# A change to a kernel

A Trainium2 kernel in Tile. Each change is traced through the code before it is run; then its result is given, and at the end why.

## The inputs

From the reference program:

~~~python
D_MODEL = 1024
BATCH = 1
SEQ = 1024
DEPTH = 1
N_META = 16
BLOCK = 128
N_PAD = BLOCK - N_META
SB_HEADS = 8
SB_HEAD_DIM = 64
SB_WIDTH = SB_HEADS * SB_HEAD_DIM
SSM_HEADS = 16
SSM_HEAD_DIM = 64
SSM_WIDTH = SSM_HEADS * SSM_HEAD_DIM
SSM_GROUPS = 2
SSM_STATE = 128
CONV_K = 4
CONV_CH = SSM_WIDTH + 2 * SSM_GROUPS * SSM_STATE
MLA_HEADS = 8
Q_LORA = 384
KV_LORA = 256
QK_NOPE = 64
QK_ROPE = 32
V_HEAD = 64
MLA_WIDTH = MLA_HEADS * V_HEAD
ROPE_BASE = 10000.0
MIX_WIDTH = SB_WIDTH + SSM_WIDTH + MLA_WIDTH
D_FF = -(-8 * D_MODEL // (3 * 256)) * 256
IN_SPLITS = (SB_WIDTH, SB_WIDTH, SB_WIDTH, SSM_WIDTH, CONV_CH, SSM_HEADS, Q_LORA, KV_LORA, QK_ROPE)
IN_DIM = 3 * SB_WIDTH + SSM_WIDTH + CONV_CH + SSM_HEADS + Q_LORA + KV_LORA + QK_ROPE
EPS = 1e-6
kernel_name = "hymba_sb_ssd_mla_hybrid"
F32 = jnp.float32
_drawn_inputs = setup_inputs
def setup_inputs(seed: int = 0) -> dict:
    key = jax.random.key(seed)
    ks = jax.random.split(key, 24)
    def dense(k, shape, fan_in):
        return jax.random.normal(k, shape, F32) * fan_in ** -0.5
    def gain(k, shape):
        return 1.0 + 0.02 * jax.random.normal(k, shape, F32)
    dt0 = jnp.exp(jax.random.uniform(ks[6], (DEPTH, SSM_HEADS), F32, math.log(1e-3), math.log(1e-1)))
    return {
        "x": jax.random.normal(ks[0], (BATCH, SEQ, D_MODEL), F32),
        "meta_tokens": jax.random.normal(ks[1], (N_META, D_MODEL), F32),
        "mix_norm_g": gain(ks[2], (DEPTH, D_MODEL)),
        "w_in": dense(ks[3], (DEPTH, D_MODEL, IN_DIM), D_MODEL),
        "conv_w": dense(ks[4], (DEPTH, CONV_K, CONV_CH), CONV_K),
        "conv_b": 0.02 * jax.random.normal(ks[5], (DEPTH, CONV_CH), F32),
        "dt_bias": dt0 + jnp.log(-jnp.expm1(-dt0)),
        "a_log": jnp.log(jax.random.uniform(ks[7], (DEPTH, SSM_HEADS), F32, 1.0, 16.0)),
        "d_skip": gain(ks[8], (DEPTH, SSM_HEADS)),
        "ssm_norm_g": gain(ks[9], (DEPTH, SSM_WIDTH)),
        "q_norm_g": gain(ks[10], (DEPTH, Q_LORA)),
        "w_uq": dense(ks[11], (DEPTH, Q_LORA, MLA_HEADS * (QK_NOPE + QK_ROPE)), Q_LORA),
        "kv_norm_g": gain(ks[12], (DEPTH, KV_LORA)),
        "w_ukv": dense(ks[13], (DEPTH, KV_LORA, MLA_HEADS * (QK_NOPE + V_HEAD)), KV_LORA),
        "w_out": dense(ks[14], (DEPTH, MIX_WIDTH, D_MODEL), MIX_WIDTH),
        "ffn_norm_g": gain(ks[15], (DEPTH, D_MODEL)),
        "w_gate": dense(ks[16], (DEPTH, D_MODEL, D_FF), D_MODEL),
        "w_up": dense(ks[17], (DEPTH, D_MODEL, D_FF), D_MODEL),
        "w_down": dense(ks[18], (DEPTH, D_FF, D_MODEL), D_FF),
        "final_norm_g": gain(ks[19], (D_MODEL,)),
    }
def setup_inputs(seed=0):
    import zlib
    import numpy as np
    out = dict(_drawn_inputs(seed))
    spreads = {}
    factors = {'mix_norm_g': 2.806,
     'conv_b': 3.101,
     'd_skip': 64.0,
     'ssm_norm_g': 15.896,
     'q_norm_g': 8.0,
     'kv_norm_g': 8.0,
     'ffn_norm_g': 4.675,
     'final_norm_g': 8.068}
    for name, (base, spread) in spreads.items():
        noise = np.random.default_rng([zlib.crc32(name.encode()), seed]).standard_normal(out[name].shape)
        drawn = base * np.exp(spread * noise) if base else spread * noise
        out[name] = __import__('jax').numpy.asarray(drawn.astype(out[name].dtype))
    for name, factor in factors.items():
        out[name] = (out[name] * factor).astype(out[name].dtype)
    return out
~~~

## The kernel

This version passes the check below. Parts that the changes do not touch are left out, as marked.

~~~python
import math
from contextlib import ExitStack
import numpy as np
import concourse.bass as bass
import concourse.tile as tile
from concourse import mybir
from concourse.masks import make_identity
from concourse._compat import with_exitstack
F32 = mybir.dt.float32
F32R = mybir.dt.float32r
BF16 = mybir.dt.bfloat16
AF = mybir.ActivationFunctionType
ALU = mybir.AluOpType
AX = mybir.AxisListType
PSUM = bass.MemoryType.PSUM
DRAM = bass.MemoryType.DRAM
D = 1024
KT = D // 128
SEQ = 1024
META = 16
T = SEQ + META
NQ = SEQ // 128
SB_HEADS = 8
MLA_HEADS = 8
SSM_HEADS = 16
CONV_CH = 1536
NCONV = CONV_CH // 128
Q_LORA = 384
KV_LORA = 256
D_FF = 2816
NF = D_FF // 128
NPLAIN = 2
EPS = 1e-6
NEG = -1e30
# ... lines 35 to 40 stand in the diff
    if n <= 512:
        return [(0, n)]
    blocks = i + 1
    if n <= 1024 and blocks <= 7:
        first = (blocks + 1) // 2 if blocks < 7 else 3
        a = 16 + 128 * first
        return [(0, a), (a, n - a)]
    a = 16 + 128 * 2
    return [(0, a), (a, 384), (a + 384, 384)]
@with_exitstack
def tile_hybrid_block(ctx: ExitStack, tc: tile.TileContext, a: dict):
    nc = tc.nc
    act, dve, pool, pe, sp = nc.scalar, nc.vector, nc.gpsimd, nc.tensor, nc.sync
    PE, DVE, ACT, SP = (getattr(mybir.EngineType, e) for e in ("PE", "DVE", "Activation", "SP"))
    def last_on(engine):
        return next(i for i in reversed(nc.cur_bb.bb.instructions) if i.engine == engine)
    def f32(ap):
        return ap.bitcast(F32)
    dram = ctx.enter_context(tc.tile_pool(name="dram", bufs=1, space=DRAM))
    const = ctx.enter_context(tc.tile_pool(name="const", bufs=1))
    wa = ctx.enter_context(tc.tile_pool(name="wa", bufs=2))
    s_vsb = dram.tile([T + 1, 512], F32, name="s_vsb")
    s_osbh = dram.tile([4, 128, SEQ], F32, name="s_osbh")
    s_osbl = dram.tile([4, 128, SEQ], F32, name="s_osbl")
    s_omla = dram.tile([4, 128, SEQ], F32, name="s_omla")
    s_ossm = dram.tile([8, 128, SEQ], F32, name="s_ossm")
    s_h = dram.tile([8, 128, SEQ], F32, name="s_h")
    s_hops = dram.tile([NF // 2, 8, 128, 512], F32, name="s_hops")
    s_w2 = dram.tile([NF // 2, 128, 512], F32, name="s_w2")
    s_hid = dram.tile([2 * NPLAIN, 128, SEQ], F32, name="s_hid")
    s_y = dram.tile([8, 128, SEQ], F32, name="s_y")
    s_xs = dram.tile([NCONV, 128, T], F32, name="s_xs")
    s_ckv = dram.tile([2, 128, T], F32, name="s_ckv")
    s_cq = dram.tile([3, 128, SEQ], F32, name="s_cq")
    s_kr = dram.tile([64, T], F32, name="s_kr")
    s_krot = dram.tile([32, T], F32, name="s_krot")
    s_kn = dram.tile([4, 128, T], F32, name="s_kn")
    s_qn = dram.tile([4, 128, SEQ], F32, name="s_qn")
    s_qr = dram.tile([2, 128, SEQ], F32, name="s_qr")
# ... lines 80 to 85 stand in the diff
    act.copy(identr, scratch[:, 0:128])
    ident = f32(identr)
    ones = const.tile([128, 128], F32, name="ones")
    dve.memset(ones, 1.0)
    halfcol = const.tile([128, 1], F32, name="halfcol")
    dve.memset(halfcol, 0.5)
    mhalf = const.tile([128, 9], F32, name="mhalf")
    dve.memset(mhalf, -0.5)
    sb_mask = const.tile([128, T], F32, name="sb_mask")
    mla_mask = const.tile([128, 512], F32, name="mla_mask")
    for m, base, fill in ((sb_mask, -1, 1.0), (mla_mask, 0, NEG)):
        pool.memset(m, 0.0)
        last = m[:, m.shape[1] - 128 :]
        pool.affine_select(
            out=last, in_=last, pattern=[[-1, 128]], compare_op=ALU.is_ge, fill=fill,
            base=base, channel_multiplier=1,
        )
    gmix = const.tile([128, KT], F32, name="gmix")
    sp.dma_start(gmix, a["gmix"])
    def load_w(src, cols=1024, wp=None, make=None):
        wp = wp or wa
        raw = wp.tile([128, 1024], F32, tag="wraw", bufs=1, name="wraw")
        sp.dma_start(raw[:, :cols], src)
        hi = make("whi") if make else wp.tile([128, 1024], F32R, tag="whi", name="whi")
        act.copy(hi[:, :cols], raw[:, :cols])
        lo = make("wlo") if make else wp.tile([128, 1024], F32R, tag="wlo", name="wlo")
        pool.tensor_tensor(lo[:, :cols], raw[:, :cols], f32(hi[:, :cols]), op=ALU.subtract)
        return hi, lo
    def dense_fm(dpool, w, nkt, m, mov, chunks, evac):
        hi, lo = w
        for c0, n in chunks:
            ps = dpool.tile([128, 512], F32, tag="d", name="d_ps")
            for kt in range(nkt):
                mh, ml = mov(kt, c0, n)
                wh = hi[:, kt * m : (kt + 1) * m]
                wl = lo[:, kt * m : (kt + 1) * m]
                pe.matmul(ps[:m, :n], wh, mh, start=(kt == 0), stop=False)
                pe.matmul(ps[:m, :n], wl, mh, start=False, stop=False)
                pe.matmul(ps[:m, :n], wh, ml, start=False, stop=(kt == nkt - 1))
            with tc.high_priority(offset=1000):
                evac(ps, c0, n)
    def token_rstd(cols, ps, squares, blocks, width, bufs=1):
        for e, (t0, w) in enumerate(blocks):
            for i, sq in enumerate(squares):
# ... lines 130 to 133 left out
        r = cols.tile([128, nb], F32, tag=f"rc{nb}", bufs=bufs, name="rc")
        e0 = 0
        if blocks[0][1] < 128:
            w = blocks[0][1]
            dve.memset(r[:, 0:1], 1.0)
            dve.tensor_scalar(r[:w, 0:1], ps[:w, 0:1], 1.0 / width, EPS, ALU.mult, ALU.add)
            e0 = 1
        dve.tensor_scalar(r[:, e0:nb], ps[:, e0:nb], 1.0 / width, EPS, ALU.mult, ALU.add)
        pool.tensor_tensor(r, r, mhalf[:, :nb], op=ALU.pow)
        return r
    def spread(row, r, blocks, t0):
        for e, (b0, w) in enumerate(blocks):
# ... lines 146 to 148 left out
    dpool = ctx.enter_context(tc.tile_pool(name="dpsum", bufs=2, space=PSUM))
    tp_st = ExitStack()
    tp = tp_st.enter_context(tc.tile_pool(name="tp", bufs=2, space=PSUM))
    def bank():
        return dpool.tile([128, 512], F32, tag="d", name="d_ps")
    hn_stack = ExitStack()
    ctx_sb = ExitStack()
    keep = hn_stack.enter_context(tc.tile_pool(name="keep", bufs=1))
# ... lines 157 to 159 left out
    fl = hn_stack.enter_context(tc.tile_pool(name="fl", bufs=2))
    def fill_tile(tag, name):
        return fl.tile([128, 388 if tag == "craw" else 384], F32, tag=tag, name=name)
    hnp = hn_stack.enter_context(tc.tile_pool(name="hnp", bufs=1))
# ... lines 164 to 166 left out
    p0 = p0_st.enter_context(tc.tile_pool(name="p0", bufs=1))
    ps0 = p0_st.enter_context(tc.tile_pool(name="ps0", bufs=1, space=PSUM))
    sbq = ctx_sb.enter_context(tc.tile_pool(name="sbq", bufs=4, side="right", reuse_waits="tile"))
    sbv = ctx_sb.enter_context(tc.tile_pool(name="sbv", bufs=2, side="right", reuse_waits="tile"))
    xT = p0.tile([128, KT, T], F32, name="xT")
    raws = [sbq.tile([128, 1024], F32, tag=tag, name="raw") for tag in ("KS", "KS", "K", "K")]
    sqs = [sbq.tile([128, 1024], F32, tag="Q", name="sqs") for _ in range(2)]
    def value_tile(name):
        return sbv.tile([128, 2304], F32R, tag="V", name=name)
    def load_x(i, pairs=range(0, KT, 2)):
        c = slice(CH_ALL[i][0], sum(CH_ALL[i]))
        for k in pairs:
            sp.dma_start(xT[:, k : k + 2, c], a["xT"][k : k + 2, :, c].rearrange("k p t -> p k t"))
    def first_weight(raw, src, hi, lo, engines, first_hi=None):
        m = 1024 // len(engines)
        for j, eng in enumerate(engines):
            c = slice(m * j, m * (j + 1))
            sp.dma_start(raw[:, c], src[:, c])
            if first_hi is dve and j == 0:
                dve.tensor_copy(hi[:, c], raw[:, c])
            else:
                act.copy(hi[:, c], raw[:, c])
            eng.tensor_tensor(lo[:, c], raw[:, c], f32(hi[:, c]), op=ALU.subtract)
        return hi, lo
    def first_operands(i):
        c = slice(CH_ALL[i][0], sum(CH_ALL[i]))
        for k in range(KT):
            g = gmix[:, k : k + 1]
            act.activation(HH[k][:, c], xT[:, k, c], AF.Identity, scale=g)
            dve.scalar_tensor_tensor(HL[k][:, c], xT[:, k, c], g, f32(HH[k][:, c]), ALU.mult, ALU.subtract)
    def chunk_squares(i):
        c0, n = CH_ALL[i]
# ... lines 199 to 204 left out
        for k in range(KT):
            x = xT[:, k, c0 : c0 + n]
            act.activation(squares[k], x, AF.Square)
            if k > 0:
                dve.tensor_tensor(acc, acc, squares[k], op=ALU.add)
        return acc
    def chunk_rstd(i, acc):
# ... lines 212 to 214 left out
        with tc.high_priority(offset=200):
# ... lines 216 to 219 left out
            act.copy(row[:, :n], rrow[:, :n])
        return r, row
    def normalise(i, row):
        c0, n = CH_ALL[i]
        c = slice(c0, c0 + n)
        for k in range(KT):
            hn = xT[:, k, c]
            dve.scalar_tensor_tensor(hn, hn, gmix[:, k : k + 1], row[:, :n], ALU.mult, ALU.mult)
            act.copy(HH[k][:, c], hn)
            (pool if k % 2 else dve).tensor_tensor(HL[k][:, c], hn, f32(HH[k][:, c]), op=ALU.subtract)
# ... lines 230 to 233 left out
    def hn_mov(kt, c0, n):
        return HH[kt][:, c0 : c0 + n], HL[kt][:, c0 : c0 + n]
    def hn_real(kt, c0, n):
        return HH[kt][:, META + c0 : META + c0 + n], HL[kt][:, META + c0 : META + c0 + n]
    def meta_tiles(work):
        tiles = [work.tile([128, 256], F32R, tag=f"pm{e}", bufs=1, name="pm") for e in range(2)]
# ... lines 240 to 242 left out
    def weighted_values(tp, pvp, work, j, rows, V, hh, dram_out, pm, base=None):
# ... lines 244 to 252 left out
        def split(pt, n):
            nb = 4 if work is not sbb else 2
            ph = work.tile([128, 512], F32R, tag="ph", bufs=nb, name="ph")
            pl = work.tile([128, 512], F32R, tag="pl", bufs=nb, name="pl")
            act.copy(ph[:, :n], pt[:, :n])
            dve.tensor_tensor(pl[:, :n], pt[:, :n], f32(ph[:, :n]), op=ALU.subtract)
            return ph, pl
        pt = tp.tile([128, 512], F32, tag="tp", name="ptm")
        pe.transpose(pt[:META, 0:128], pe_odd[:, 0:META], ident)
        pe.transpose(pt[:META, 128:256], pe_even[:, 0:META], ident)
# ... lines 263 to 265 left out
        for g in range(j + 1):
            last = g == j
            pt = tp.tile([128, 512], F32, tag="tp", name="ptg")
            for e in range(2):
                k0 = META + 128 * (2 * g + e)
# ... lines 271 to 277 left out
        half = work.tile([64, 256], F32, tag="half", bufs=1, name="half")
# ... lines 279 to 315 left out
    def load_values(work, src, p, stage):
        cols = slice(128 * p, 128 * (p + 1))
        V = values_tile(work)
        for b0, parts in value_parts():
            raw = stage.tile([128, 5, 2, 64], F32, tag="vst", bufs=1, name="vst")
            for rows, bs in parts:
                dst = slice(b0 + bs.start, b0 + bs.stop)
# ... lines 323 to 327 left out
    def load_value_steps(work, stage, p):
        cols = slice(128 * p, 128 * (p + 1))
        V = values_tile(work)
        last = work.tile([128, 2, NQ], F32, tag="vlast", name="vlast")
        for half in (slice(0, 64), slice(64, 128)):
            for h in range(2):
                c0 = 128 * p + 64 * h
                src = s_vsb[META + 128 :: 128, c0 : c0 + 64].rearrange("b d -> d b")
                sp.dma_start(last[half, h], src)
        for b0, parts in value_parts():
            raw = stage.tile([128, 5, 2, 64], F32, tag="vst", bufs=1, name="vst")
            prev = stage.tile([128, 5, 2, 64], F32, tag="vsp", bufs=1, name="vsp")
            for rows, bs in parts:
                t0, _ = BLOCKS[b0 + bs.start]
                nb, n = bs.stop - bs.start, rows.stop - rows.start
                for dst, r0 in ((raw, 1 + t0), (prev, t0)):
                    src = s_vsb[r0 : r0 + nb * n, cols].rearrange("(b p) (h d) -> p b h d", p=n, h=2)
# ... lines 345 to 373 left out
        act.activation(d1, d1, AF.Exp, scale=-1.0)
# ... lines 375 to 389 left out
    def running_sums(d1):
# ... lines 391 to 403 left out
        for i, (t0, n) in enumerate(CH_ALL):
# ... lines 405 to 411 left out
            src = acs[:, n - 128 * nb : n].rearrange("h (b t) -> h b t", b=nb)
            sp.dma_start(s_sum[3 * i + 3 - nb : 3 * i + 3].rearrange("b h t -> h b t"), src)
    def conv_unit(u):
        lead = 4
        def evac(ps, t0, m):
# ... lines 417 to 422 left out
            for k in range(3):
                back = 3 - k
                skip = max(0, back - (c0 - t0))
# ... lines 426 to 510 left out
        def k_evac(ps, c0, n, row=None):
# ... lines 512 to 518 left out
        def q_evac(ps, c0, n, row=None):
# ... lines 520 to 527 left out
        return [wa.tile([128, 1024], F32R, tag=tag, name=name) for tag in ("whi", "wlo")]
# ... lines 529 to 533 left out
    first = chunk_squares(0)
# ... lines 535 to 553 left out
        c0, n = CH_ALL[i]
# ... lines 555 to 582 left out
    with ctx_sb as st:
        sbb = st.enter_context(tc.tile_pool(name="sbb", bufs=2, side="right", reuse_waits="tile"))
        sc = st.enter_context(tc.tile_pool(name="sc1", bufs=3, space=PSUM, reuse_waits="tile"))
        pvp = st.enter_context(tc.tile_pool(name="pv1", bufs=1, space=PSUM, reuse_waits="tile"))
# ... lines 587 to 624 left out
    def spread_row(row, r, blocks, chunks, scale=1.0):
        for c0, m in chunks:
# ... lines 627 to 632 left out
    ga = ctx.enter_context(tc.tile_pool(name="ga", bufs=1, side="right", reuse_waits="tile"))
    grow = ga.tile([128, T], F32, name="grow")
    with ExitStack() as st:
        la = st.enter_context(tc.tile_pool(name="la", bufs=1, side="right", reuse_waits="tile"))
        p2_st = ExitStack()
        p2 = p2_st.enter_context(tc.tile_pool(name="p2", bufs=2, side="right", reuse_waits="tile"))
        yps = st.enter_context(tc.tile_pool(name="yps", bufs=4, space=PSUM, reuse_waits="tile"))
# ... lines 640 to 644 left out
        def ssd_chunk(c):
# ... lines 646 to 651 left out
            X = p2.tile([128, D], F32, tag="X", name="X")
# ... lines 653 to 668 left out
            for g in range(2):
# ... lines 670 to 673 left out
                L = p2.tile([128, 8, 128], F32, tag="L", name="L")
# ... lines 675 to 688 left out
                if c > 0:
# ... lines 690 to 696 left out
                    def place(h):
                        return yd[64 * (h % 2) : 64 * (h % 2) + 64, 128 * (h // 2) : 128 * (h // 2 + 1)]
                if c < 8:
# ... lines 700 to 704 left out
                    else:
# ... lines 706 to 708 left out
                        dve.tensor_tensor(S[g], S[g], sps, op=ALU.add)
                if c > 0:
                    for h0 in range(0, 8, 2):
                        for h in (h0, h0 + 1):
                            pe.matmul(place(h), old[:, 64 * h : 64 * (h + 1)], ea[:, h, :], start=True, stop=False)
                        for h in (h0, h0 + 1):
                            hh = 8 * g + h
                            pe.matmul(place(h), X[:, hh * 64 : (hh + 1) * 64], L[:, h, :], start=False, stop=True)
                    for j in range(4):
                        x = xs[:, 4 * g + j]
                        dve.scalar_tensor_tensor(
                            x, x, dsk[:, 4 * g + j : 4 * g + j + 1], yd[:, 128 * j : 128 * (j + 1)], ALU.mult, ALU.add
# ... lines 721 to 734 left out
        def latent(src, nt, n, gain, r, blocks, chunks, scale=1.0):
            H, L = [], []
            for u in range(nt):
                raw = row_tile("lraw")
                sp.dma_start(raw[:, :n], src[u])
                hi = la.tile([128, T], F32R, tag="lat", bufs=6, name="lhi")
                lo = la.tile([128, T], F32R, tag="lat", bufs=6, name="llo")
                act.activation(hi[:, :n], raw[:, :n], AF.Copy, scale=gain[:, u : u + 1])
                dve.scalar_tensor_tensor(
                    lo[:, :n], raw[:, :n], gain[:, u : u + 1], f32(hi[:, :n]), ALU.mult, ALU.subtract
                )
                H.append(hi)
                L.append(lo)
            row = la.tile([128, T], F32, tag="lrow", bufs=1, name="lrow")
            spread_row(row, r, blocks, chunks, scale)
            return (lambda kt, c0, m: (H[kt][:, c0 : c0 + m], L[kt][:, c0 : c0 + m])), row
        def scaled_unit(w, nkt, mov, chunks, n, row, dst):
# ... lines 752 to 755 left out
            sp.dma_start(dst, t[:, :n])
# ... lines 757 to 761 left out
        dve.tensor_tensor(kx[0:32], kx[0:32], ky[0:32], op=ALU.add)
        sp.dma_start(s_krot, kx[0:32])
        ck_mov, ck_row = latent(s_ckv, 2, T, gkv, ck_r, BLOCKS, CH_ALL)
        wv = load_w(a["w_v"])
        for b, (t0, w) in enumerate(BLOCKS):
            ps = bank()
            for kt in range(2):
                ch, cl = ck_mov(kt, t0, w)
                ws = slice(512 * kt, 512 * kt + 512)
                pe.matmul(ps[:w], ch, wv[0][:, ws], start=(kt == 0), stop=False)
                pe.matmul(ps[:w], cl, wv[0][:, ws], start=False, stop=False)
                pe.matmul(ps[:w], ch, wv[1][:, ws], start=False, stop=(kt == 1))
            t = row_tile("vtok")
            act.activation(t[:w, :512], ps[:w], AF.Copy, scale=ck_r[:w, b : b + 1])
            act.dma_start(s_v[b, :w], t[:w, :512])
        wk = load_w(a["w_ukv"])
        for p in range(4):
            scaled_unit([x[:, 256 * p : 256 * (p + 1)] for x in wk], 2, ck_mov, CH_ALL, T, ck_row, s_kn[p])
        cq_mov, cq_row = latent(s_cq, 3, SEQ, gq, cq_r, real, CH_REAL, 1.0 / math.sqrt(96.0))
        ct, sn = row_tile("ct"), row_tile("sn")
        sp.dma_start(ct[:, :SEQ], a["q_cos"])
        sp.dma_start(sn[:, :SEQ], a["q_sin"])
        for t in (ct, sn):
            pool.tensor_tensor(t[:, :SEQ], t[:, :SEQ], cq_row[:, :SEQ], op=ALU.mult)
        for p in range(4):
            if p % 2 == 0:
                wq = load_w(a["w_uq"][p // 2], 768)
            scaled_unit([x[:, 384 * (p % 2) : 384 * (p % 2 + 1)] for x in wq], 3, cq_mov, CH_REAL, SEQ, cq_row, s_qn[p])
        wq = load_w(a["w_uq"][2], 768)
        w1, w2 = ([x[:, 384 * e : 384 * (e + 1)] for x in wq] for e in range(2))
        rot = [row_tile("rot") for _ in range(2)]
        for c0, n in CH_SHORT:
            c = slice(c0, c0 + n)
            banks = []
            dense_fm(dpool, w1, 3, 128, cq_mov, [(c0, n)], lambda ps, *_: banks.append(ps))
            dense_fm(dpool, w2, 3, 128, cq_mov, [(c0, n)], lambda ps, *_: banks.append(ps))
            for half, (op, ta, tb) in enumerate(((ALU.subtract, ct, sn), (ALU.add, sn, ct))):
                t = fill_tile("cacc", "rope")
                dve.tensor_tensor(rot[half][:, c], banks[0][:, :n], ta[:, c], op=ALU.mult)
                dve.tensor_tensor(t[:, :n], banks[1][:, :n], tb[:, c], op=ALU.mult)
                dve.tensor_tensor(rot[half][:, c], rot[half][:, c], t[:, :n], op=op)
        for half in range(2):
            sp.dma_start(s_qr[half], rot[half][:, :SEQ])
    def h_tile(name, dt=F32):
        return hp.tile([128, SEQ], dt, tag="h", name=name)
    def hid_tile(name, dt=F32R):
        return hid.tile([128, SEQ], dt, tag="hid", name=name)
    def h_tile(name, dt=F32):
        return hp.tile([128, SEQ], dt, tag="h", name=name)
    with ExitStack() as st:
        ml = st.enter_context(tc.tile_pool(name="ml", bufs=2, side="right", reuse_waits="tile"))
        mr = st.enter_context(tc.tile_pool(name="mr", bufs=2, side="right", reuse_waits="tile"))
        sc = st.enter_context(tc.tile_pool(name="sc4", bufs=3, space=PSUM, reuse_waits="tile"))
        pvp = st.enter_context(tc.tile_pool(name="pv4", bufs=1, space=PSUM, reuse_waits="tile"))
        def mla_load(h):
            p, hr = h // 2, slice(64 * (h % 2), 64 * (h % 2) + 64)
            out = []
            for cols, parts in (
                (SEQ, [(s_qn[p, hr], 0, 64), (s_qr[0, 16 * h : 16 * h + 16], 64, 80), (s_qr[1, 16 * h : 16 * h + 16], 80, 96)]),
                (T, [(s_kn[p, hr], 0, 64), (s_krot, 64, 96)]),
            ):
                raw = ml.tile([128, T], F32, tag="st", name="st")
                for src, r0, r1 in parts:
                    sp.dma_start(raw[r0:r1, :cols], src)
                hi = ml.tile([128, T], F32R, tag=f"hi{cols}", name="mhi")
                lo = ml.tile([128, T], F32R, tag=f"lo{cols}", name="mlo")
                for c in (slice(0, 512), slice(512, cols)):
                    act.copy(hi[:96, c], raw[:96, c])
                    pool.tensor_tensor(lo[:96, c], raw[:96, c], f32(hi[:96, c]), op=ALU.subtract)
                out += [hi, lo]
            return out
        def mla_row(proj, i, total):
            QH, QL, KH, KL = proj
            n_all = META + 128 * (i + 1)
# ... lines 836 to 841 left out
            banks = []
            for x, (c0, n) in enumerate(chunks):
# ... lines 844 to 848 left out
                if last:
                    dve.tensor_tensor_reduce(
                        ps[:, :n], ps[:, :n], mla_mask[:, 512 - n :], -1.0, sm[:, 0:1] if nch == 2 else -NEG,
                        ALU.add, ALU.min, sm[:, x : x + 1],
                    )
                else:
                    dve.tensor_reduce(sm[:, x : x + 1], ps[:, :n], AX.X, ALU.max, negate=True)
                banks.append((ps, c0, n))
            bias = sm[:, nch - 1 : nch]
            if nch > 2:
                bias = sm[:, 3:4]
                dve.tensor_reduce(bias, sm[:, 0:nch], AX.X, ALU.min)
            for x, (ps, c0, n) in enumerate(banks):
                acc = total if nch == 1 else sm[:, 4 + x : 5 + x]
                sign = -1.0 if x == nch - 1 else 1.0
                act.activation(pr[:, c0 : c0 + n], ps[:, :n], AF.Exp, scale=sign, bias=bias, accum_out=acc)
            if nch > 1:
                dve.tensor_reduce(total, sm[:, 4 : 4 + nch], AX.X, ALU.add)
            return pr
        def mla_head(c):
            nonlocal V
            p, h = c // 2, c % 2
            if h == 0:
                V = load_values(mr, s_v, p, ml)
            proj = mla_load(c)
            inv = mr.tile([128, NQ], F32, tag="inv", bufs=2, name="inv")
            for j in range(NQ // 2):
                rows = [mla_row(proj, i, inv[:, i : i + 1]) for i in (2 * j, 2 * j + 1)]
                weighted_values(tp, pvp, mr, j, rows, V, h, s_omla[p, 64 * h : 64 * (h + 1)], pms[j % 2])
                if j == 1 and c == MLA_HEADS - 1:
                    inverse_sums(c, inv, 0, NQ // 2)
            inverse_sums(c, inv, NQ // 2 if c == MLA_HEADS - 1 else 0, NQ)
        def inverse_sums(c, inv, i0, i1):
            n = i1 - i0
            pt = tp.tile([128, 512], F32, tag="tp", name="invt")
            pe.transpose(pt[:n, 0:128], inv[:, i0:i1], ident)
# ... lines 885 to 894 stand in the diff
        h_st = ExitStack()
        hp = h_st.enter_context(tc.tile_pool(name="hp", bufs=8, reuse_waits="tile"))
        gssm = ga.tile([128, KT], F32, name="gssm")
# ... lines 898 to 927 stand in the diff
            for f in range(KT):
                if f % nf == 0:
                    w = load_w(weights[f // nf])
# ... lines 931 to 939 stand in the diff
    def ffn_bank():
        return pp.tile([128, 512], F32, tag="b", name="b_ps")
    def split(hi, lo, value, eng):
        act.copy(hi, value)
        eng.tensor_tensor(lo, value, f32(hi), op=ALU.subtract)
    def sub(out, x, y):
        dve.tensor_tensor(out, x, y, op=ALU.subtract)
    def add(out, x, y, eng=None):
        (eng or dve).tensor_tensor(out, x, y, op=ALU.add)
    UH, UL = {}, {}
    cols = ctx.enter_context(tc.tile_pool(name="cols", bufs=1, side="right", reuse_waits="tile"))
    gffn = cols.tile([128, KT], F32, name="gffn")
    sp.dma_start(gffn, a["ffn_g"])
    gfin = cols.tile([128, KT], F32, name="gfin")
    sp.dma_start(gfin, a["fin_g"])
    hid = ctx.enter_context(tc.tile_pool(name="hid", bufs=9, side="right", reuse_waits="tile"))
    hic = ctx.enter_context(tc.tile_pool(name="hic", bufs=1, side="right", reuse_waits="tile"))
    hib = ctx.enter_context(tc.tile_pool(name="hib", bufs=2, side="right", reuse_waits="tile"))
    tq = ctx.enter_context(tc.tile_pool(name="tq", bufs=10, side="right", reuse_waits="tile"))
    ub_st = ExitStack()
    ub = ub_st.enter_context(tc.tile_pool(name="ub", bufs=5, side="right", reuse_waits="tile"))
    ue = ub_st.enter_context(tc.tile_pool(name="ue", bufs=2, side="right", reuse_waits="tile"))
    uc = ub_st.enter_context(tc.tile_pool(name="uc", bufs=1, side="right", reuse_waits="tile"))
    def q_tile(name):
        return tq.tile([128, 512], F32, tag="q", name=name)
    def row_sums(squares):
        blocks = [(128 * b, 128) for b in range(4)]
        r = token_rstd(cols, bank(), squares, blocks, D, bufs=2)
        return r, blocks
    def row_spread(r, blocks):
        ps = bank()
        spread(ps, r, blocks, 0)
        return ps
    def normed(k, c):
        u = hT[k][:, HALF[c]]
# ... lines 975 to 977 left out
    def hid_tile(name, dt=F32R):
        nonlocal nhid
        pl, bufs = {1: (hic, 1), 2: (hib, 2), 3: (hib, 2)}.get(nhid % 12, (hid, 9))
        nhid += 1
        return pl.tile([128, SEQ], dt, tag="hid", bufs=bufs, name=name)
    def raw_tile(pl, src=None, dt=F32):
        t = pl.tile([128, 1024], dt, tag="raw", bufs={"ub": 5, "ue": 2, "uc": 1}.get(pl.name, 8), name="raw")
        if src is not None:
            sp.dma_start(t, src)
        return t
    def banks4():
        return [ffn_bank(), ffn_bank(), ffn_bank(), bank()]
    def gather(banks, o0, s):
        for o in range(4):
            add(hT[o0 + o][:, s], hT[o0 + o][:, s], banks[o])
    def operand():
        t = hid_tile("op")
        return t[:, HALF[0]], t[:, HALF[1]]
    def u_late(nm, i, value, eng, make):
        t = make(nm, F32R)
        split(t[:, HALF[0]], t[:, HALF[1]], value, eng)
        UH.setdefault(nm, []).append(t[:, HALF[0]])
        UL.setdefault(nm, []).append(t[:, HALF[1]])
    t = [hid_tile("rows") for _ in range(6)]
    rows, inv = [], grow[:, :SEQ]
    homes = [(raw_tile(ue, dt=F32R), raw_tile(ue, dt=F32R)), (t[0], t[1]), (t[4], t[5]), (t[2], t[3])]
    for kt in range(4):
        hi, lo = homes[kt]
        raw = xr_raw() if kt < 3 else None
        for s in HALF if kt == 3 else (slice(0, SEQ),):
            x = raw if kt < 3 else q_tile("rraw")
            sp.dma_start(x, s_omla[kt, :, s])
            for half in range(2):
                sp.dma_start(inv[64 * half : 64 * half + 64, s], s_inv[2 * kt + half, s].partition_broadcast(64))
            eng = pool if kt < 3 else dve
            eng.tensor_tensor(x, x, inv[:, s], op=ALU.mult)
            split(hi[:, s], lo[:, s], x, eng)
        rows.append((hi, lo))
    xr_st.close()
    ws = [load_w(a["w_o1"][3][g], make=hid_tile if g % 2 else None) for g in range(4)]
    loaded = last_on(SP)
    f1_st = ExitStack()
    f1a = f1_st.enter_context(tc.tile_pool(name="f1a", bufs=1, reuse_waits="tile"))
    f1x = f1_st.enter_context(tc.tile_pool(name="f1x", bufs=6, reuse_waits="tile"))
    def f1_tile(pl, tag, bufs, cols=512, dt=F32):
        return pl.tile([128, cols], dt, tag=tag, bufs=bufs, name=tag)
    def load_first(src):
        hi, lo = load_w(src[0])
        return {i + 1: (hi[:, s], lo[:, s]) for i, s in enumerate(HALF)}
    class GateUp:
# ... lines 1028 to 1031 left out
        def load_early(self):
            for src in (a["w_gate"], a["w_up"]):
                raw = wa.tile([128, 1024], F32, tag="wraw", bufs=1, name="wraw")
                sp.dma_start(raw, src[2 * self.p])
                w = {}
                for i in (1, 2):
                    w[i] = f1_tile(f1x, "wh", 6, dt=F32R), f1_tile(f1x, "wl", 6, dt=F32R)
                    split(*w[i], raw[:, HALF[i - 1]], pool)
                self.w.append(w)
        def load(self, first=True):
            for j, src in enumerate((a["w_gate"], a["w_up"])):
                raw = [f1_tile(f1a, "raw", 4, 1024) for _ in range(2)]
                for e in range(2):
                    sp.dma_start(raw[e], src[2 * self.p + e])
                self.raw.append([raw[i][:, s] for i in range(2) for s in HALF])
                if not first:
                    self.w.append({})
                if len(self.w) == 2 or not first:
                    continue
                hi = wa.tile([128, 1024], F32R, tag="whi", name="whi")
                lo = wa.tile([128, 1024], F32R, tag="wlo", name="wlo")
                split(hi, lo, raw[0], pool)
                self.w.append({1: (hi[:, HALF[0]], lo[:, HALF[0]]), 2: (hi[:, HALF[1]], lo[:, HALF[1]])})
        def sums(self):
            if self.p == 0:
                self.s2 = [q_tile("s2") for _ in range(2)]
            else:
                both = wa.tile([128, 1024], F32, tag="wraw", bufs=1, name="s2")
                self.s2 = [both[:, s] for s in HALF]
            for s2, (a11, a12, a21, a22) in zip(self.s2, self.raw):
                sub(a21, a11, a21)
                sub(s2, a22, a21)
                add(a11, s2, a11)
                sub(a12, a12, s2)
        def split_sums(self, which=(6, 5, 7, 3, 4)):
            for i in which:
                for j in range(2):
                    a11, a12, a21, a22 = self.raw[j]
                    hi, lo = f1_tile(f1x, "wh", 6, dt=F32R), f1_tile(f1x, "wl", 6, dt=F32R)
                    split(hi, lo, {6: self.s2[j], 5: a11, 7: a21, 3: a12, 4: a22}[i], (dve, pool)[i in (6, 7, 4) or self.p == 0 and i == 5])
                    self.w[j][i] = hi, lo
        def product(self, i, u, bank, start, stop, part=slice(0, 8)):
            if i in self.before:
                self.before.pop(i)()
            banks, skip = bank, not start
            for j, k in [(j, k) for j in range(2) for k in range(4)][part]:
                hi, lo = self.w[j][i]
                ks = slice(128 * k, 128 * (k + 1))
                pe.matmul(banks[j], hi[:, ks], UH[u][k], start=start and k == 0, stop=False, skip_group_check=skip)
                pe.matmul(banks[j], lo[:, ks], UH[u][k], start=False, stop=False, skip_group_check=skip)
                pe.matmul(banks[j], hi[:, ks], UL[u][k], start=False, stop=stop and k == 3, skip_group_check=skip)
# ... lines 1083 to 1094 left out
        def hid_sums(self, q):
# ... lines 1096 to 1100 left out
            if q == 1:
                into(h[1], h[3], h[1], ALU.subtract)
                self.store(7, h[1])
                into(h[0], h[1], h[0], ALU.add)
                self.store(6, h[0])
                into(h[3], h[3], h[0], ALU.subtract)
                self.store(5, h[3])
            if q == 2:
                into(h[2], h[2], h[0], ALU.subtract)
# ... lines 1110 to 1113 left out
        def top_first(self):
            A = self.A = [ffn_bank() for _ in range(2)]
# ... lines 1116 to 1120 left out
        def top_second(self, part=slice(0, 8)):
# ... lines 1122 to 1150 left out
    NP = NF // 2
# ... lines 1152 to 1157 left out
    def last_rows(f, c):
        ps = (bank, ffn_bank)[c]()
        wh, wl = (x[:, 512 * (f % 2) : 512 * (f % 2 + 1)] for x in ws[f // 2])
        s = HALF[c]
        for kt, (hi, lo) in enumerate(rows):
            ks = slice(128 * kt, 128 * (kt + 1))
# ... lines 1164 to 1166 left out
        with tc.high_priority(offset=1000):
# ... lines 1168 to 1184 left out
    with tc.high_priority(offset=400):
# ... lines 1186 to 1191 left out
    for nm, u, k0 in (("B11", u11, 0), ("B21", u21, 4)):
# ... lines 1193 to 1204 left out
    with tc.high_priority(offset=100):
# ... lines 1206 to 1213 left out
        for w, src in zip(unit.w, (a["w_gate"], a["w_up"])):
            w.update(load_first(src))
    unit.top_first()
    with tc.high_priority(offset=400):
# ... lines 1218 to 1229 left out
    with tc.high_priority(offset=1000):
# ... lines 1231 to 1257 left out
    unit.before = {3: before3, 7: before7, 4: before4}
    unit.rest()
    for p in range(1, NP):
# ... lines 1261 to 1266 left out
        if p == NP - 1:
            ub_st.close()
            fr = ctx.enter_context(tc.tile_pool(name="fr", bufs=1, side="right", reuse_waits="tile"))
# ... lines 1270 to 1272 left out
    fo = ctx.enter_context(tc.tile_pool(name="fo", bufs=1, reuse_waits="tile"))
    f2 = ctx.enter_context(tc.tile_pool(name="f2", bufs=1, reuse_waits="tile"))
# ... lines 1275 to 1280 left out
    def operand():
        nonlocal nop
        t = fo.tile([128, 1024], F32R, tag="op", bufs=4, name="op") if nop % 16 >= 12 else hid_tile("op")
        nop += 1
        return t
    hT = [f2.tile([128, SEQ], F32, name=f"hF{k}") for k in range(KT)]
    both = wa.tile([128, 1024], F32, tag="wraw", bufs=1, name="E1")
    E1 = [t[:, s] for t in (grow, both) for s in HALF]
    pending = []
    def operands(i, p):
        raw = next_raw()
        left = raw[:, HALF[0]]
        a11, a21, a12, a22 = (a["w_down"][2 * p + e][:, s] for e in range(2) for s in HALF)
# ... lines 1294 to 1311 left out
            hi, lo = (wa.tile([128, 1024], F32R, tag=f"w{x}", name=f"w{x}") for x in ("hi", "lo"))
# ... lines 1313 to 1318 left out
    def product(i, banks, start):
        for p in range(NPLAIN, NP):
            hi, lo = operands(i, p)
            hh, hl = hi[:, HALF[1]], lo[:, HALF[1]]
            for o in range(4):
                os = slice(128 * o, 128 * (o + 1))
                first, last = start and p == NPLAIN, p == NP - 1
# ... lines 1326 to 1328 left out
    lo, hi = HALF
# ... lines 1330 to 1354 left out
    for f in range(2 * NPLAIN):
        parts = []
        for src in (a["w_down"][f], s_hid[f]):
# ... lines 1358 to 1363 left out
    def down(o, t0, n):
# ... lines 1365 to 1367 left out
        ps = ffn_bank()[:, :n]
        for e, (w, h) in enumerate(last):
            wh, wl = (x[:, os] for x in w[o // 4])
# ... lines 1371 to 1401 left out
        with tc.high_priority(offset=1000):
# ... lines 1403 to 1412 left out
        with tc.high_priority(offset=100):
# ... lines 1414 to 1421 left out
                t = f2.tile([128, 1024], F32, tag="raw", bufs=8, name="outt")[:, : ng * n].rearrange("p (o t) -> p o t", o=ng)
# ... lines 1423 to 1429 left out
    rstds = wa.tile([128, 1024], F32, tag="wraw", bufs=1, name="rstds")
    r0, _ = last_part(0, 512)
# ... lines 1432 to 1510 left out
~~~

## The check

Each version is built for the chip and then run in the instruction-level simulator with its race detector on. The run must end, and the outputs must be finite and agree with the reference within bounds. A version can fail by a data race, a semaphore race, a deadlock, NaN or inf, wrong values, a read of memory that it has not written, or a refusal by the build. The simulator fills memory that was never written with NaN and refuses most reads of bytes that still belong to an earlier tile. Tile gives a tile its slot at its first write; tiles of one tag take their slots in the order in which the code first writes them, while other ready work may be reordered; a deadlock over slots is found when the kernel is built.

## Change 1, to the kernel above

~~~diff
--- before.py
+++ after.py
@@ -35,6 +35,7 @@
 CH_ALL = [(0, 272), (272, 384), (656, 384)]
 CH_REAL = [(0, 512), (512, 512)]
 CH_SHORT = [(0, 384), (384, 384), (768, 256)]
+HALVES = (slice(0, 512), slice(512, 1024))
 BLOCKS = [(0, META)] + [(META + 128 * b, 128) for b in range(NQ)]
 def key_chunks(i):
     n = 16 + 128 * (i + 1)
@@ -80,6 +81,8 @@
     s_v = dram.tile([9, 128, 512], F32, name="s_v")
     s_sum = dram.tile([9, 16, 128], F32, name="s_sum")
     s_inv = dram.tile([MLA_HEADS, SEQ], F32, name="s_inv")
+    s_wo = dram.tile([4, 2, 128, 1024], F32, name="s_wo")
+    s_to = dram.tile([4, 128, 5, 512], F32, name="s_to")
     scratch = wa.tile([128, 1024], F32, tag="wraw", bufs=1, name="masks")
     make_identity(nc, scratch[:, 0:128])
     identr = const.tile([128, 128], F32R, name="identr")
@@ -885,10 +888,27 @@
             rows = mr.tile([NQ, 128], F32, tag="invr", bufs=1, name="invr")[:n]
             dve.reciprocal(rows, pt[:n, 0:128])
             sp.dma_start(s_inv[c, 128 * i0 : 128 * i1].rearrange("(i p) -> i p", p=128), rows)
+        wsp = hn_stack.enter_context(tc.tile_pool(name="wsp", bufs=4))
+        def weight_sums(quarters, out):
+            a11, a12, a21, a22 = t = [wsp.tile([128, 512], F32, tag="ws", name="ws") for _ in range(4)]
+            for dst, src in zip(t, quarters):
+                sp.dma_start(dst, src)
+            for i, (x, y, op, z) in enumerate(
+                ((a11, a21, ALU.subtract, a21), (a22, a21, ALU.subtract, a22), (a22, a11, ALU.add, a11), (a12, a22, ALU.subtract, a12))
+            ):
+                pool.tensor_tensor(z, x, y, op=op)
+                sp.dma_start(out[i], z)
+        def out_weight_sums(n):
+            op, cols = n // 2, HALVES[n % 2]
+            g1, g2 = a["w_o1"][1], a["w_o1"][2]
+            quarters = [w[:, cols] for w in (g1[op], g2[op], g1[2 + op], g2[2 + op])]
+            weight_sums(quarters, [s_wo[i, op, :, cols] for i in range(4)])
         V = None
         pms = meta_tiles(mr)
         for c in range(MLA_HEADS):
             mla_head(c)
+            if 1 <= c <= 4:
+                out_weight_sums(c - 1)
         gate_r = gate_units()
         spread_row(grow, gate_r, real, CH_REAL)
         hn_stack.close()
@@ -898,30 +918,19 @@
         sp.dma_start(gssm, a["ssm_g"])
         hT = [h_tile(f"hT{k}") for k in range(KT)]
         xr_st = ExitStack()
-        xr = xr_st.enter_context(tc.tile_pool(name="xr", bufs=10, reuse_waits="tile"))
+        xr = xr_st.enter_context(tc.tile_pool(name="xr", bufs=11, reuse_waits="tile"))
         def xr_tile(dt=F32R):
             return xr.tile([128, 1024], dt, tag="raw", name="raw")
         def xr_raw():
-            return xr.tile([128, 1024], F32, tag="tmp", bufs=2, name="xraw")
+            return xr.tile([128, 1024], F32, tag="tmp", bufs=3, name="xraw")
         def out_rows(src, k0, nk, weights):
-            H, L = [], []
-            for kt in range(k0, k0 + nk):
-                hi, lo = xr_tile(), xr_tile()
-                if src is s_ossm:
-                    raw = xr_raw()
-                    sp.dma_start(raw, src[kt])
-                    dve.tensor_tensor(raw, raw, grow[:, :SEQ], op=ALU.mult)
-                    act.activation(hi, raw, AF.Copy, scale=gssm[:, kt : kt + 1])
-                    dve.scalar_tensor_tensor(lo, raw, gssm[:, kt : kt + 1], f32(hi), ALU.mult, ALU.subtract)
-                H.append(hi)
-                L.append(lo)
-            if src is not s_ossm:
-                for c0, n in CH_REAL:
-                    for e in range(nk):
-                        for dst, part in zip((H[e], L[e]), src):
-                            sp.dma_start(f32(dst[:, c0 : c0 + n]), part[k0 + e, :, c0 : c0 + n])
-                for k in range(KT):
-                    sp.dma_start(hT[k], a["xT"][k, :, META:])
+            H, L = [xr_tile() for _ in range(nk)], [xr_tile() for _ in range(nk)]
+            for c0, n in CH_REAL:
+                for e in range(nk):
+                    for dst, part in zip((H[e], L[e]), src):
+                        sp.dma_start(f32(dst[:, c0 : c0 + n]), part[k0 + e, :, c0 : c0 + n])
+            for k in range(KT):
+                sp.dma_start(hT[k], a["xT"][k, :, META:])
             def mov(kt, c0, n):
                 return H[kt][:, c0 : c0 + n], L[kt][:, c0 : c0 + n]
             nf = KT // nk
@@ -931,9 +940,70 @@
                 def evac(ps, c0, n):
                     dve.tensor_tensor(hT[f][:, c0 : c0 + n], hT[f][:, c0 : c0 + n], ps, op=ALU.add)
                 dense_fm(dpool, [x[:, 128 * nk * (f % nf) :] for x in w], nk, 128, mov, CH_REAL, evac)
+        def state_operands():
+            lo, hi = HALVES
+            X = {i: [[xr_tile(), xr_tile()] for _ in range(2)] for i in (1, 2)}
+            for k in range(4):
+                x, y, z = (xr_raw() for _ in range(3))
+                for t, kt, i in ((x, k, 1), (y, 4 + k, 2)):
+                    sp.dma_start(t, s_ossm[kt])
+                    dve.scalar_tensor_tensor(t, t, gssm[:, kt : kt + 1], grow[:, :SEQ], ALU.mult, ALU.mult)
+                    h, l = (d[:, HALVES[k % 2]] for d in X[i][k // 2])
+                    act.copy(h, t[:, lo])
+                    dve.tensor_tensor(l, t[:, lo], f32(h), op=ALU.subtract)
+                pool.tensor_tensor(z[:, lo], y[:, hi], x[:, hi], op=ALU.subtract)
+                pool.tensor_tensor(x[:, hi], x[:, hi], x[:, lo], op=ALU.subtract)
+                pool.tensor_tensor(z[:, hi], y[:, hi], x[:, hi], op=ALU.subtract)
+                pool.tensor_tensor(y[:, lo], y[:, lo], z[:, hi], op=ALU.subtract)
+                act.dma_start(s_to[k, :, 0:1], x[:, hi].rearrange("p (o c) -> p o c", o=1))
+                act.dma_start(s_to[k, :, 1:3], y.rearrange("p (o c) -> p o c", o=2))
+                act.dma_start(s_to[k, :, 3:5], z.rearrange("p (o c) -> p o c", o=2))
+            return X
+        def state_rows():
+            X = state_operands()
+            place = {5: 0, 4: 1, 3: 2, 7: 3, 6: 4}
+            g1, g2 = a["w_o1"][1], a["w_o1"][2]
+            def operand(i):
+                X[i] = []
+                for e in range(2):
+                    raw, h, l = xr_raw(), xr_tile(), xr_tile()
+                    src = s_to[2 * e : 2 * e + 2, :, place[i]].rearrange("k p c -> p k c")
+                    sp.dma_start(raw.rearrange("p (k c) -> p k c", k=2), src)
+                    act.copy(h, raw)
+                    (dve, pool)[e].tensor_tensor(l, raw, f32(h), op=ALU.subtract)
+                    X[i].append((h, l))
+            def step(op, banks, i, start, out):
+                src = {1: g1[op], 2: g2[op], 4: g2[2 + op], 7: s_wo[0, op], 6: s_wo[1, op], 5: s_wo[2, op], 3: s_wo[3, op]}
+                wh, wl = load_w(src[i])
+                for e, ps in enumerate(banks):
+                    for k in range(4):
+                        ks = slice(512 * e + 128 * k, 512 * e + 128 * (k + 1))
+                        h, l = (t[:, HALVES[k % 2]] for t in X[i][k // 2])
+                        first, skip = start and k == 0, not start
+                        pe.matmul(ps, wh[:, ks], h, start=first, stop=False, skip_group_check=skip)
+                        pe.matmul(ps, wl[:, ks], h, start=False, stop=False, skip_group_check=skip)
+                        pe.matmul(ps, wh[:, ks], l, start=False, stop=k == 3, skip_group_check=skip)
+                    with tc.high_priority(offset=1000):
+                        for half, c in out:
+                            t = hT[4 * half + 2 * op + e][:, HALVES[c]]
+                            dve.tensor_tensor(t, t, ps, op=ALU.add)
+            operand(6)
+            for n, turn in enumerate(
+                (
+                    ((1, ((0, 1), (1, 0), (1, 1))), (2, ((0, 0),))),
+                    ((6, ((1, 0),)), (5, ((1, 1),)), (3, ((0, 1),))),
+                    ((7, ((1, 1),)), (4, ((1, 0),))),
+                )
+            ):
+                if n > 0:
+                    for i in ((5, 3), (7, 4))[n - 1]:
+                        operand(i)
+                for op in range(2):
+                    banks = [bank(), bank()]
+                    for j, (i, out) in enumerate(turn):
+                        step(op, banks, i, j == 0, out)
         out_rows((s_osbh, s_osbl), 0, 4, a["w_o1"][0])
-        out_rows(s_ossm, 0, 4, a["w_o1"][1])
-        out_rows(s_ossm, 4, 4, a["w_o1"][2])
+        state_rows()
     tp_st.close()
     pp = ctx.enter_context(tc.tile_pool(name="pp", bufs=6, space=PSUM, reuse_waits="tile"))
     HALF = (slice(0, 512), slice(512, 1024))
~~~

### Trace

1. Hunks in order.
 - `HALVES`: two module-level column slices.
 - `s_wo` [4,2,128,1024] and `s_to` [4,128,5,512]: new DRAM tiles.
 - `wsp`: SBUF pool, tag `ws`, 4 slots of 2 KiB, in `hn_stack`; `weight_sums` and `out_weight_sums` run after heads 1 to 4.
 - `xr`: tag `raw` goes from 10 to 11 slots, tag `tmp` from 2 to 3, each slot 4 KiB.
 - `out_rows`: the `s_ossm` branch goes; the loads for `s_osbh`/`s_osbl` and `hT` stay.
 - `state_operands`, `state_rows`: a seven-product scheme in place of two `out_rows` calls. It uses tags `raw`, `tmp`, `whi`/`wlo`/`wraw` and PSUM tag `d` of `dpool`, with evacuations into `hT`.

2. Weight sums. Calls come with n = 0, 1, 2, 3, giving `op, cols` = (0, first half), (0, second), (1, first), (1, second). `out[i]` is `s_wo[i, op, :, cols]`, so all four i, both op and all 1024 columns are written. In `weight_sums` the first result is a11−a21, then a22 minus that, then that plus a11, then a12 minus the second. They land in i = 0, 1, 2, 3. `step` reads `7: s_wo[0, op]`, `6: s_wo[1, op]`, `5: s_wo[2, op]`, `3: s_wo[3, op]`. That matches `sums`/`split_sums` in `GateUp`, where 7 is a21, 6 is s2, 5 is a11 and 3 is a12. All four `ws` tiles of one call are live together, and 4 slots hold them. The next call waits for their stores, which need nothing later.

3. Are these operands legal? `pool.tensor_tensor` reads and writes SBUF only. The evacuation reads one PSUM tensor on VectorE, and `act.copy(h, raw)` is SBUF to SBUF. `sp.dma_start(out[i], z)` is a plain copy with equal 128 by 512 shapes. Nothing here touches PSUM from GpSimd.

4. Scratch of the state operands. For k = 0, x and y hold `s_ossm[0]` and `s_ossm[4]`, scaled in place. The stores put x[:, hi] in slot 0, y in 1 and 2, z in 3 and 4. `place` has 5→0, 4→1, 3→2, 7→3, 6→4. With x = (b11, b12) and y = (b21, b22): z lo = b22−b12 (7), x hi = b12−b11 (5), z hi = b22−(b12−b11) (6), y lo = b21−z hi (4, negated Winograd term), y hi = b22 (3). The order of writes keeps each source intact: z[:, lo] reads x[:, hi] before the second line overwrites it. Every part of `s_to` read later is written for k = 0..3. `tmp` needs three tiles per k and has three slots, each freed once that k's stores end.

5. `raw` slots. `out_rows` takes H and L, 8 tiles. `X[1]` and `X[2]` in `state_operands` take 2·2·2 = 8 more. `operand(i)` runs `for e in range(2)` and makes h and l each time, so 4 tiles per operand. Tag `raw` has 11 slots. The first 8 are free once `dense_fm` of `out_rows` ends.

6. `operand(6)` with X1 and X2 live: 8 + 4 = 12 tiles against 11. Does that hang? The twelfth first write, the Pool subtract for e = 1, finds no slot until an X1 or X2 tile is released. Turn 0 reads only X1 and X2, and both ops of turn 0 take banks and weights from other tags. The Pool subtract in `load_w` is separate ready work that may be scheduled ahead of the stalled one. After `step(1)` of op 1, X1 frees four slots and the twelfth tile gets one. This overflow resolves, at a cost in time.

7. Turn 1. `for i in ((5, 3), (7, 4))[n - 1]: operand(i)` makes X5 and X3 before the op loop. Turn 1 is `(6, …), (5, …), (3, …)`, run for op = 0 and again for op = 1. Each of X6, X5 and X3 is therefore read in both trips. X1 and X2 are gone by then, so live tiles are 4 + 4 + 4 = 12, again with 11 slots. The first eleven in code order are X6 (4), X5 (4) and X3's h and l for e = 0 and h for e = 1. The twelfth is X3's l for e = 1, which is read at k = 2 and 3 of `step(op, banks, 3, …)`.

8. Can any of those 11 free a slot before the twelfth is written? X6 is released after its last reader, the matmuls of `step(1, banks, 6, …)`. X5's last reader is `step(1, banks, 5, …)`. Both write op 1's banks, from `banks = [bank(), bank()]`, which come from `dpool`, tag `d`, made with `bufs=2`. Op 0 holds both slots through its three steps, since 6, 5 and 3 accumulate into the same two banks with evacuations between.

9. The cycle, then: op 0's banks are released only after the matmuls and evacuations of `step(0, banks, 3, …)`. Those matmuls read X3's last l tile. Its first write needs a `raw` slot, so it needs X6, X5 or X3 released. Each of those needs op 1's matmuls, which need op 0's banks. Reordering cannot help: step 6 of op 1 has no bank slot to be moved forward into. `tp` is another tag and lends `dpool` nothing.

10. Turn 2 for completeness: X7 and X4 are 8 tiles and fit once turn 1 is past. Accumulation is by `start and k == 0` once per bank and turn, with later steps `start=False`, so each bank's sum runs on as the scheme intends; turn 0's products 1 and 2 go to the four quadrants with P1 into three, then P1+P2 into (0,0).

11. Space. While `xr` is open beside `hid`, `tq` and `ub`: const about 7.4 KiB, `wa` 20, `hp` 32, `xr` 14·4 = 56, right-side pools about 100 (36+4+8+20+20+8+4) and `ga` with `cols` about 4.6. That is about 220 KiB, where the passing version had about 212. The Trainium skill's SBUF page gives 224 KiB active and about 208 usable after descriptor scratch; the passing version already exceeds 208 by this count, so that reserve evidently does not bind in this form. Within 224 KiB the new total fits, though some lines are unseen, so a refusal for space is possible and unproven.

12. Weighing: the weight sums, term placement and operands hold up. The slot count in turn 1 is certain on every schedule: twelve `raw` tiles must be alive with eleven slots, and the only release lies behind two PSUM slots already held. The forecast is a deadlock over slots found when the kernel is built, ahead of the lesser possibility of a space refusal.

Verdict before the run: it deadlocks (chance of passing: 4 in 100).

### Result

The version deadlocked.

~~~text
DeadlockException: Deadlock detected!
Tile raw_11478 (needed by I-11481, InstTensorTensor from kernel.py::973) is waiting for a slot of tag 'raw' (without tag= or offset=, a tile's tag is its name) of pool 'xr' (bufs=11); all of that tag's slots are held by raw_11307, raw_11308, raw_11313, raw_11314, raw_11459, raw_11460, raw_11465, raw_11466, raw_11471, raw_11472, raw_11477.
Tile xraw_11690 (needed by I-11693, InstDMACopy from kernel.py::971) is waiting for a slot of tag 'tmp' of pool 'xr' (bufs=3); all of that tag's slots are held by xraw_11476, xraw_11678, xraw_11684.
Tile d_ps_11580 (needed by I-11588, InstMatmult from kernel.py::983) is waiting for a slot of tag 'd' of pool 'dpsum' (bufs=2); all of that tag's slots are held by d_ps_11482, d_ps_11483.
Tile wraw_11646 (needed by I-11647, InstDMACopy from kernel.py::111) is waiting for a slot of tag 'wraw' (without tag= or offset=, a tile's tag is its name) of pool 'wa' (bufs=1); all of that tag's slots are held by wraw_11614.
Tile whi_11616 (needed by I-11617, InstTensorCopy from kernel.py::113) is waiting for a slot of tag 'whi' (without tag= or offset=, a tile's tag is its name) of pool 'wa' (bufs=2); all of that tag's slots are held by whi_11550, whi_11584.
If the tiles on a line above must be live at the same time, raise bufs= for their tag or give some of them another tag.
  line 1576, in kernel: with tile.TileContext(nc, schedule_with_timeline_sim=True) as tc:
~~~

## Trying a fix

Steps 7 to 9 found this fault. The message's raw_11478 is the twelfth tile, X3's last `l`, facing eleven held slots (bufs=11); d_ps_11482 and d_ps_11483 are op 0's banks, and d_ps_11580 is op 1's waiting bank. Product 3 needs its own turn, which costs no SBUF.

~~~diff
--- before.py
+++ after.py
@@ -992,10 +992,11 @@
                 (
                     ((1, ((0, 1), (1, 0), (1, 1))), (2, ((0, 0),))),
-                    ((6, ((1, 0),)), (5, ((1, 1),)), (3, ((0, 1),))),
+                    ((6, ((1, 0),)), (5, ((1, 1), (0, 1)))),
+                    ((3, ((0, 1),)),),
                     ((7, ((1, 1),)), (4, ((1, 0),))),
                 )
             ):
                 if n > 0:
-                    for i in ((5, 3), (7, 4))[n - 1]:
+                    for i in ((5,), (3,), (7, 4))[n - 1]:
                         operand(i)
                 for op in range(2):
~~~

Turn 1 now needs only X6 and X5, 8 tiles. X3's twelfth first write may wait, but X6 is released by work that needs no X3 tile. Quadrant (0,1) receives products 6 plus 5, then 3, the same sum with different rounding. No slot or pool grows. What remains is a numerical or later slot fault that the deadlock hid; the seven-product algebra recounts correctly, so passing is likely. Chance of passing: 82 in 100.

The patched version passed the check.

The build now gets past slot allocation and the outputs agree; the patched version was not run on a chip. The run does not show how often a twelfth tile still waits. The patch cures the fault. It gives up product 3's accumulation in PSUM onto products 6 and 5: products 6, 5 and 3 reach quadrant (0,1) in two additions into `hT` instead of one, besides the addition of product 1 in turn 0. No other printed place needs mending, since step 6's overflow resolves.

## Why change 1 failed

The deciding rule comes from the code and the message: a tag's slots must cover the tiles that have to live together. A tile that waits for a slot is harmless while some holder's last reader can run without it. Before the change each `out_rows` call made 8 `raw` tiles against 10 slots, and no call's tiles were needed by a later one.

On a chip. The build stops while the instructions are being ordered, so no program exists and nothing reaches a chip.

The trace in hindsight. Steps 7 to 9 decided it, and the message bears them out. The build went on to X3's tiles, which confirms that the overflow in step 6 (X1, X2 and X6, 12 against 11) resolved. That overflow stands in the patched version too, and X3's twelfth tile there likewise waits only for work that can run. The space doubt in step 11 rested partly on unseen lines and a guess about the reserve; the patched version keeps `xr` at 14 slots, 56 KiB, and builds.

To carry over. When a change reuses several operands across an outer loop whose accumulators hold every PSUM slot of their tag, count all the operand tiles that stay live over both trips and compare the count with `bufs`.
